# A change to a kernel

A Trainium2 kernel in raw Bass. Each change is traced through the code before it is run; then its result is given, and at the end why.

## The inputs

From the reference program:

~~~python
D_MODEL = 1024
BATCH = 1
SEQ = 1024
DEPTH = 1
DEC_BATCH = 8
DEC_SEQ = 1
PAST_LEN = 256
PAGE_SIZE = 128
N_HEADS = 8
HEAD_DIM = 64
V_DIM = 2 * HEAD_DIM
QK_WIDTH = N_HEADS * 2 * HEAD_DIM
ATTN_WIDTH = N_HEADS * V_DIM
ROPE_THETA = 10000.0
Q_BLOCK = 128
POOL_WINDOWS = (2, 4, 8, 16)
POOL_GROUPS = len(POOL_WINDOWS)
POOL_GROUP_DIM = 128
POOL_WIDTH = POOL_GROUPS * POOL_GROUP_DIM
POOL_OUT_DIM = D_MODEL // POOL_GROUPS
POOL_BUF = max(POOL_WINDOWS) - 1
N_BRANCHES = 2
IN_COLS = 2 * QK_WIDTH + ATTN_WIDTH + POOL_WIDTH + N_BRANCHES * D_MODEL
N_GROUPS = 4
EXPERTS_PER_GROUP = 4
N_EXPERTS = N_GROUPS * EXPERTS_PER_GROUP
TOP_K_IN_GROUP = 2
EXPERT_FF = D_MODEL // 4
LN_EPS = 1e-5
SUBLN_EPS = 1e-5
N_MOD = 6
kernel_name = "hybrid_pool_diffattn_hmoe_decode_step"
~~~

The reference program's inputs, by name, type and shape:

~~~text
x_prompt: float32 [1, 1024, 1024]
x_sample: float32 [8, 1, 1024]
cache_k: float32 [1, 20, 128, 8, 2, 64]
cache_v: float32 [1, 20, 128, 8, 128]
state_pool: float32 [1, 8, 15, 512]
page_table: int32 [8, 2]
c_prompt: float32 [1, 1024]
c_sample: float32 [8, 1024]
w_ada: float32 [1, 1024, 6144]
b_ada: float32 [1, 6144]
w_in: float32 [1, 1024, 5632]
lambda_q1: float32 [1, 64]
lambda_k1: float32 [1, 64]
lambda_q2: float32 [1, 64]
lambda_k2: float32 [1, 64]
subln_g: float32 [1, 128]
w_pool: float32 [1, 4, 128, 256]
pool_scale: float32 [1, 1024]
w_out: float32 [1, 1024, 1024]
ln1_g: float32 [1, 1024]
ln1_b: float32 [1, 1024]
w_group: float32 [1, 1024, 4]
b_group: float32 [1, 4]
w_router: float32 [1, 1024, 16]
b_router: float32 [1, 16]
w_e_gate: float32 [1, 16, 1024, 256]
w_e_up: float32 [1, 16, 1024, 256]
w_e_down: float32 [1, 16, 256, 1024]
ln2_g: float32 [1, 1024]
ln2_b: float32 [1, 1024]
~~~

## The kernel

This version passes the check below. Parts that the changes do not touch are left out, as marked.

~~~python
from contextlib import ExitStack
import numpy as np
import concourse.bass as bass
from concourse import mybir
F32 = mybir.dt.float32
F32R = mybir.dt.float32r
BF16 = mybir.dt.bfloat16
I32 = mybir.dt.int32
U32 = mybir.dt.uint32
ALU = mybir.AluOpType
ACT = mybir.ActivationFunctionType
AX = mybir.AxisListType
P = 128
D = 1024
KC = D // P
SEQ = 1024
NS = 8
T = SEQ + NS
PIECE = T // 3
NT = SEQ // P
H = 8
# ... lines 22 to 36 left out
SLOT_TILES = (2 * T + NE * (P - 1)) // P
# ... lines 38 to 42 left out
for _n, _w in (("ident", 128), ("mask", 128), ("tri", 128), ("half", 2), ("delta", 64), ("coef_a", 1), ("coef_b", 1),
# ... lines 44 to 47 left out
def constants():
# ... lines 49 to 53 left out
    put("ident", np.eye(P))
# ... lines 55 to 72 left out
    pos = np.concatenate([np.arange(SEQ), np.full(NS, PAST)]).astype(np.float32)
# ... lines 74 to 76 left out
class Event:
    def __init__(self, sem, per, first=0):
        self.sem, self.per, self.first = sem, per, first
    def wait(self, eng, h, k):
        eng.wait_ge(self.sem, h * self.per + (self.first + k + 1))
    def wait_first(self, eng, k):
        eng.wait_ge(self.sem, k + 1)
class Chain:
    def __init__(self, eng, sem):
        self.eng, self.sem, self.base, self.n = eng, sem, 0, 0
# ... lines 87 to 90 left out
    def loop(self, start, end, per):
        chain = self
        class _Loop:
            def __enter__(self):
                self.before = chain.n
                self.cm = chain.eng.Fori(start, end)
# ... lines 97 to 99 left out
            def __exit__(self, *a):
                r = self.cm.__exit__(*a)
                used = chain.n - self.before
                assert used == per or a[0], ("chained instructions in a turn", used)
# ... lines 104 to 109 left out
def _build(nc, ctx, I, O):
    def sb(name, shape, dt):
        return ctx.enter_context(nc.sbuf_tensor(name, shape, dt))
    def sem(name):
        return ctx.enter_context(nc.semaphore(name))
# ... lines 115 to 119 left out
    F = sb("F", [P, NF], F32)
# ... lines 121 to 127 left out
        def take(self, n, *dims):
            a = self.t[:, self.at:self.at + n]
            self.at += n
            assert self.at <= self.size, (self.at, self.size)
            if len(dims) == 2:
                a = a.rearrange("p (a b) -> p a b", a=dims[0])
            if len(dims) == 3:
                a = a.rearrange("p (a b c) -> p a b c", a=dims[0], b=dims[1])
            return a
# ... lines 137 to 139 left out
    ident, ones = const("ident"), const("ones")
    S = ctx.enter_context(nc.psum_tensor("S", [P, 2048], F32))
    TB = [ctx.enter_context(nc.psum_tensor(f"T{i}", [P, 512], F32)) for i in range(2)]
    OB = ctx.enter_context(nc.psum_tensor("OB", [P, 512], F32))
    PB = ctx.enter_context(nc.psum_tensor("PB", [P, 512], F32))
# ... lines 145 to 158 left out
    qs = smp.take(8)
    ks = smp.take(8)
# ... lines 161 to 169 left out
    pool_d = dram("pool_d", [8, P, T])
    mg_d = dram("mg_d", [8, P, T])
    x1_d = dram("x1_d", [T, D])
    h2_d = dram("h2_d", [T, D])
# ... lines 174 to 192 left out
    def apart(eng):
        eng.sem_inc(waits_apart, 1)
    v_chain, a_chain = sem("vector_chain"), sem("scalar_chain")
    f = Pool_(F, NF)
    cossin = f.take(2 * T, 2, T)
# ... lines 198 to 209 left out
    hT = [r.take(KC * T, KC, T) for _ in range(2)]
    whl = [[r.take(KC * P, KC, P) for _ in range(2)] for _ in range(2)]
# ... lines 212 to 226 left out
    f.take(2 * T)
    ubuf = f.take(16 + T)
    sA = f.take(16 + SEQ)
    sB = f.take(16 + SEQ)
    pooled = f.take(T)
    poolo = [f.take(T) for _ in range(2)]
# ... lines 233 to 235 left out
    wp32 = f.take(256)
    upo = f.take(128)
    uso = f.take(128)
    wraw = [f.take(KC * P, KC, P) for _ in range(2)]
    r1 = Pool_(R, NR)
    r1.at = r_heads
    plr = [r1.take(T) for _ in range(2)]
    wpr = [r1.take(256) for _ in range(2)]
    w_landed = [sem(f"w_landed{i}") for i in range(2)]
# ... lines 245 to 251 stand in the diff
    stT_ready, stT_copied = sem("stT_ready"), sem("stT_copied")
    pool_split, pool_ready, pool_out = sem("pool_split"), sem("pool_ready"), sem("pool_out")
    pool_st = [sem(f"pool_st{i}") for i in range(2)]
    uT_ready, uT_copied, u_st = sem("uT_ready"), sem("uT_copied"), sem("u_st")
    state_st = sem("state_st")
    pl_hi = sem("pl_hi")
    pooled_done = sem("pooled_done")
    wp_landed = sem("wp_landed")
    f = Pool_(F, NF)
    f.take(2 * T)
    cosT, sinT = cossin[:, 0, :], cossin[:, 1, :]
    Pr = f.take(2 * SEQ, 2, SEQ)
    Wt = f.take(2 * SEQ, 2, SEQ)
    q32, k32, v32 = f.take(T), f.take(T), f.take(T)
    gate = [f.take(T) for _ in range(2)]
    poolc = f.take(T)
    O32 = f.take(T)
    kout = f.take(SEQ, 8, P)
    vt32 = f.take(SEQ, 8, P)
    KV = f.take(16 * P, 16, P)
    wraw2 = [f.take(KC * P, KC, P) for _ in range(2)]
    swp = f.take(PIECE)
    kso, vso = f.take(P), f.take(P)
    ps32 = f.take(PAST + 2)
    os32 = f.take(P)
    W8 = f.take(128, 16, 8)
    sq = Pr[:, :, :].rearrange("p a b -> p (a b)")[:, 0:T]
    rst = Wt[:, :, :].rearrange("p a b -> p (a b)")[:, 0:T]
    Bd = O32[:, 0:1024].rearrange("p (b f) -> p b f", b=8)
    r2 = Pool_(R, NR)
    r2.at = r_heads
    qhl = [r2.take(2 * SEQ, 2, SEQ) for _ in range(2)]
    khl = [r2.take(SEQ) for _ in range(2)]
    vhl = [r2.take(SEQ, 8, P) for _ in range(2)]
    wt = [[r2.take(512, 2, 256) for _ in range(2)] for _ in range(2)]
    def ev(name, per, first=0):
        return Event(sem(name), per, first)
    s_ready, smax, exp_done, comb = ev("s_ready", 8), ev("smax", 8), ev("exp_done", 8), ev("comb", 8)
    t_ready, wt_hi, wt_lo, pv_done = ev("t_ready", 10), ev("wt_hi", 10), ev("wt_lo", 10), ev("pv_done", 10)
    o_copied = ev("o_copied", 4)
    kt_ready, kt_copied = ev("kt_ready", 5), ev("kt_copied", 5)
# ... lines 293 to 298 stand in the diff
    merged = ev("merged", 2)
    k_landed, v_landed = sem("kpages_landed"), sem("vpages_landed")
    poolc_landed = sem("poolc_landed")
    mg_st = sem("merged_stored")
    kout_st, vout_st, kvs_st = sem("kout_stored"), sem("vout_stored"), sem("kvs_stored")
    qzero = sem("qzero")
    f = Pool_(F, NF)
    wo32 = f.take(4096, 4, D)
    mt32 = [f.take(D, KC, P) for _ in range(2)]
# ... lines 308 to 389 left out
    def landed_value(h, c):
        if c % 2 == 0:
            return h * 48 + 16 * (2 + c // 2 + 1)
        return h * 32 + 16 * (2 + c // 2 + 1)
# ... lines 394 to 396 left out
    def _(sp):
        with nc.allow_non_contiguous_dma(reason="small tables by feature"):
# ... lines 399 to 406 left out
            for n in range(8):
                ada(n, n % 2, n, n - 1 if n >= 2 else None)
                if n == 1:
# ... lines 410 to 412 left out
                    sp.dma_start(cossin, I["rope"]).then_inc(ld_small, 16)
# ... lines 414 to 418 left out
            with sp.Fori(0, (NADA - 8) // 2) as i:
# ... lines 420 to 423 left out
            def wchunk(col, b, landed):
                sp.dma_start(wraw[b], w_in[:, :, bass.ds(col, P)]).then_inc(w_landed[b], 16)
            sp.dma_start(stt[0:120, :], I["state_pool"][0].rearrange("b r c -> (b r) c")).then_inc(ld_pool, 16)
            for g in range(4):
                if g >= 2:
                    w_hi.wait_first(sp, g - 2)
                    w_lo.wait_first(sp, g - 2)
# ... lines 431 to 440 left out
            def chunk(h, c):
                before = -1 if c == 0 else c - 2 if c > 1 else -2
                w_lo.wait(sp, h, before)
                w_hi.wait(sp, h, before)
                col = h * P + COLS[c]
                sp.dma_start(wraw2[c % 2], w_in[:, :, bass.ds(col, P)]).then_inc(w_landed[c % 2], 16)
            def pages(h, table, landed):
                apart(sp)
# ... lines 449 to 452 left out
            def step(h, nxt, first):
                if nxt:
                    chunk(h + 1, 0)
                if not first:
                    os_ready.wait(sp, h, -1)
                pages(h, ck, k_landed)
                if nxt:
                    chunk(h + 1, 1)
                if not first:
                    sp.wait_ge(mg_st, h * 16)
                sp.dma_start(poolc, pool_d[bass.ds(h, 1), :, :].rearrange("a p n -> (a p) n")).then_inc(poolc_landed, 16)
                sT_done.wait(sp, h, 0)
                pages(h, cv, v_landed)
                if nxt:
# ... lines 467 to 471 left out
            with sp.Fori(1, H - 1) as h:
                step(h, True, False)
            step(H - 1, False, False)
            sp.wait_ge(mg_st, 16 * H)
# ... lines 476 to 499 left out
            with sp.Fori(1, NT // 2) as i:
# ... lines 501 to 512 left out
            def experts(n, b, later):
                if later is not None:
                    sp.wait_ge(xg_landed[b], later)
                    apart(sp)
# ... lines 517 to 531 left out
            with sp.Fori(1, SLOT_TILES // 2) as i:
# ... lines 533 to 550 left out
    def _(pe):
        mm, tr = nc.tensor.matmul, nc.tensor.transpose
# ... lines 553 to 558 left out
        for k in range(KC):
            last = tr(TB[0][:, 9 * k:9 * k + 9], crow[0:9, k * P:(k + 1) * P], ident[0:9, 0:9])
# ... lines 561 to 569 left out
        for n in range(8):
# ... lines 571 to 574 left out
            for q in range(2):
                last = tr(TB[1][:, 9 * q:9 * q + 9], modrow[n % 2][0:9, q * P:(q + 1) * P], ident[0:9, 0:9])
            last.then_inc(modT_done, 1)
        with pe.Fori(0, (NADA - 8) // 2) as i:
# ... lines 579 to 582 left out
        for k in range(KC):
            for q in range(2):
# ... lines 585 to 587 left out
                for t in range(4):
                    last = tr(TB[n % 2][:, t * P:(t + 1) * P], xr[:, 4 * q + t, k * P:(k + 1) * P], ident)
                last.then_inc(xT_done, 1)
        for k in range(KC):
            last = tr(OB[:, NS * k:NS * k + NS], xr[0:NS, NT, k * P:(k + 1) * P], ident[0:NS, 0:NS])
        last.then_inc(xT_done, 1)
        stage_end(pe, 0)
        def piece(b, s):
            for k in range(KC):
                last = mm3(PB[:, 0:PIECE], [w[:, k, :] for w in whl[b]],
                           [x[:, k, s * PIECE:(s + 1) * PIECE] for x in hT], start=(k == 0), stop=(k == KC - 1))
            return last
        pe.wait_ge(ld_pool, 16)
        for g in range(4):
            last = tr(TB[0][:, 120 * g:120 * g + 120], stt[0:120, g * P:(g + 1) * P], ident[0:120, 0:120])
        last.then_inc(stT_ready, 1)
        pe.wait_ge(stT_copied, 1)
        for g in range(4):
            w_hi.wait_first(pe, g)
            w_lo.wait_first(pe, g)
            for s in range(3):
                if 3 * g + s:
                    piece_copied.wait_first(pe, 3 * g + s - 1)
                piece(g % 2, s).then_inc(piece_ready.sem, 1)
            piece_copied.wait_first(pe, 3 * g + 2)
            if g:
                pe.wait_ge(uT_copied, 2 * g)
            tr(OB[0:BUF, 0:P], ubuf[:, 16 + SEQ - BUF:16 + SEQ], ident)
            tr(OB[0:NS, P:2 * P], ubuf[:, 16 + SEQ:16 + T], ident).then_inc(uT_ready, 1)
            pe.wait_ge(pool_split, 2 * (g + 1))
            pe.wait_ge(pl_hi, 2 * (g + 1))
            for c in range(2):
                for s in range(3):
                    n = 6 * g + 3 * c + s
                    if n >= 2:
                        pe.wait_ge(pool_out, n - 1)
                    mm3(TB[n % 2][:, 0:PIECE], [w[:, c * P:(c + 1) * P] for w in wpr],
                        [x[:, s * PIECE:(s + 1) * PIECE] for x in plr]).then_inc(pool_ready, 1)
        stage_end(pe, 1)
        def proj(h, n):
            c = n // 3
# ... lines 629 to 645 stand in the diff
                src = (k32, v32)[n // 2]
                for t in range(4):
                    last = tr(TB[n % 2][:, t * P:(t + 1) * P], src[:, (4 * (n % 2) + t) * P:(4 * (n % 2) + t + 1) * P], ident)
            else:
                tr(TB[0][0:NS, 0:P], k32[:, SEQ:T], ident)
                last = tr(TB[0][0:NS, P:2 * P], v32[:, SEQ:T], ident)
            last.then_inc(kt_ready.sem, 1)
        def scores(h, i):
            L = (i + 1) * P
            for m in range(2):
                for a in range(0, L, 512):
                    n = max(min(512, L - a), 256)
                    out = S[:, m * SEQ + a:m * SEQ + a + n]
                    q, k = [x[:, m, i * P:(i + 1) * P] for x in qhl], [x[:, a:a + n] for x in khl]
                    mm(out, q[0], k[1], start=True, stop=False)
                    mm(out, q[1], k[0], start=False, stop=False)
                    if a + 512 >= L:
# ... lines 663 to 675 stand in the diff
                    w8_done.wait(pe, h, 0)
                elif n == 6:
                    osT_copied.wait(pe, h, 0)
                if n >= 2:
                    wt_lo.wait(pe, h, n - 2)
                for j in range(2):
                    for t in range(2):
                        last = tr(TB[n % 2][:, (2 * j + t) * P:(2 * j + t + 1) * P],
                                  Wt[:, t, (2 * g + j) * P:(2 * g + j + 1) * P], ident)
                last.then_inc(t_ready.sem, 1)
            def product(g):
                n = at + g
                wt_hi.wait(pe, h, n)
                wt_lo.wait(pe, h, n)
                if g == 0 and p > 0:
                    o_copied.wait(pe, h, p - 1)
                for j in range(2):
# ... lines 693 to 704 stand in the diff
            if not first:
                ln_done.wait(pe, h, -1)
            scores(h, 0)
            kt_copied.wait(pe, h, 4)
            bd_done.wait(pe, h, 0)
            for b in range(2):
                last = mm(TB[b][:, :], ones, Bd[:, 4 * b:4 * b + 4, :], start=True, stop=True)
            last.then_inc(qbc_ready.sem, 1)
# ... lines 713 to 719 stand in the diff
                    v_lo.wait(pe, h, 0)
# ... lines 721 to 730 stand in the diff
                        tr(TB[1][0:16, j * P:(j + 1) * P], sT[:, j, :], ident)
                    mm(TB[1][0:16, PAST:PAST + 1], sE[:, :, :], ones[:, 0:1], start=True, stop=True).then_inc(sT_ready.sem, 1)
                if i == 4:
                    pn_done.wait(pe, h, 0)
                    wt_lo.wait(pe, h, 1)
                    apart(pe)
                    for j in range(2):
                        tr(TB[1][:, j * 16:j * 16 + 16], ps32[0:16, j * P:(j + 1) * P], ident[0:16, 0:16])
                    mm(TB[1][0:NS, 32:33], const("sel")[0:16, :], ps32[0:16, PAST:PAST + 1], start=True, stop=True)\
                        .then_inc(pnT_ready.sem, 1)
                if i == 6:
                    w8_done.wait(pe, h, 0)
                    wt_lo.wait(pe, h, 4)
                    pe.wait_ge(v_landed, (h + 1) * 256)
# ... lines 745 to 754 stand in the diff
                kv_rows(h + 1, 1)
            exp_done.wait(pe, h, 7)
            sq_done.wait(pe, h, 0)
            for s in range(3):
                mm(Sb[s][:, 0:PIECE], ones, sq[:, s * PIECE:(s + 1) * PIECE], start=True, stop=True).then_inc(ms_ready.sem, 1)
            if nxt:
                proj(h + 1, 9)
                kv_rows(h + 1, 2)
                kv_rows(h + 1, 3)
# ... lines 764 to 774 left out
        with pe.Fori(1, H - 1) as h:
            step(h, True, False)
        step(H - 1, False, False)
# ... lines 778 to 791 left out
        def router(n, b, rows):
# ... lines 793 to 795 left out
            for k in range(KC):
                last = tr(TB[k // 4][:, (k % 4) * P:(k % 4) * P + rows], h2t[b][0:rows, k * P:(k + 1) * P], ident[0:rows, 0:rows])
# ... lines 798 to 801 left out
            for k in range(KC):
                last = mm(PB[0:rows, 0:20], h2T[:, k, 0:rows], wrgv[:, k, :], start=(k == 0), stop=(k == KC - 1))
# ... lines 804 to 807 left out
        with pe.Fori(1, NT // 2) as i:
# ... lines 809 to 819 left out
        def turn_rows(n, b, landed, later):
# ... lines 821 to 823 left out
            for k in range(KC):
                last = tr(TB[k // 4][:, (k % 4) * P:(k % 4 + 1) * P], xg[b][:, k * P:(k + 1) * P], ident)
# ... lines 826 to 840 left out
        def turn_act(n, later):
# ... lines 842 to 844 left out
            for c in range(2):
                last = tr(PB[:, c * P:(c + 1) * P], av[:, c * P:(c + 1) * P], ident)
# ... lines 847 to 859 left out
        def tile4(n, b, landed, before, more=True):
# ... lines 861 to 870 left out
        with pe.Fori(1, SLOT_TILES // 2 - 1) as i:
# ... lines 872 to 879 left out
    def _(act):
        A = Chain(act, a_chain)
        def sig(ins, event, h, k):
            ins.then_inc(event.sem, 1)
            event.wait(act, h, k)
        def act_(out, in_, func=ACT.Copy, **kw):
            return nc.scalar.activation(out, in_, func, **kw)
# ... lines 887 to 893 left out
        with act.Fori(0, (NADA - 8) // 2) as i:
# ... lines 895 to 901 left out
        act_(hT[0][:, :, SEQ:T], hs32).then_inc(h_hi, 1)
# ... lines 903 to 908 left out
        for g in range(4):
            act.wait_ge(w_landed[g % 2], 16 * (g // 2 + 1))
            if g >= 2:
                piece_ready.wait_first(act, 3 * (g - 2) + 2)
            act_(whl[g % 2][0], wraw[g % 2]).then_inc(w_hi.sem, 1)
# ... lines 914 to 921 left out
            for s in range(3):
                piece_ready.wait_first(act, 3 * g + s)
                act_(ubuf[:, 16 + s * PIECE:16 + (s + 1) * PIECE], PB[:, 0:PIECE]).then_inc(piece_copied.sem, 1)
# ... lines 925 to 934 left out
            for c in range(2):
# ... lines 936 to 938 left out
                for s in range(3):
                    n = 3 * ch + s
                    act.wait_ge(pool_ready, n + 1)
                    act_(poolo[c][:, s * PIECE:(s + 1) * PIECE], TB[n % 2][:, 0:PIECE], ACT.Copy, scale=pscale[:, ch:ch + 1])\
                        .then_inc(pool_out, 1)
                act.wait_ge(pool_out, 3 * ch + 3)
                act.dma_start(pool_d[ch], poolo[c]).then_inc(pool_st[c], 16)
        stage_end(act, 1)
        def split(h, c):
            act.wait_ge(w_landed[c % 2], landed_value(h, c))
            if c == 0:
                piece_ready.wait(act, h, -1)
            elif c == 1:
                piece_ready.wait(act, h, -4 if not isinstance(h, int) or h else -1)
# ... lines 953 to 975 stand in the diff
                act.wait_ge(kout_st, h * 16)
                act.wait_ge(vout_st, h * 16)
                act.wait_ge(kvs_st, h * 32)
            if n < 4:
                dst = (kout, vt32)[n // 2]
                sig(act_(dst[:, 4 * (n % 2):4 * (n % 2) + 4, :], TB[n % 2][:, :].rearrange("p (a b) -> p a b", a=4)), kt_copied, h, n)
            if n == 1:
                act.dma_start(nk_p[0, :, :, bass.ds(h, 1), :].rearrange("p t a d -> p t (a d)"), kout).then_inc(kout_st, 16)
            if n == 3:
                act.dma_start(nv_p[0, :, :, bass.ds(h, 1), :].rearrange("p t a d -> p t (a d)"), vt32).then_inc(vout_st, 16)
            if n == 4:
                A(act_(kso[0:NS, :], TB[0][0:NS, 0:P]))
                sig(act_(vso[0:NS, :], TB[0][0:NS, P:2 * P]), kt_copied, h, 4)
                act.dma_start(nk_s[0, :, bass.ds(h, 1), :].rearrange("b a d -> b (a d)"), kso[0:NS, :]).then_inc(kvs_st, 16)
                act.dma_start(nv_s[0, :, bass.ds(h, 1), :].rearrange("b a d -> b (a d)"), vso[0:NS, :]).then_inc(kvs_st, 16)
        def operands_qk(h, first):
            if not first:
                s_ready.wait(act, h, -1)
            piece_rope.wait(act, h, 5)
            A(act_(qhl[0][0:HD, 0, :], q32[0:HD, 0:SEQ]))
            A(act_(qhl[0][HD:P, 1, :], q32[HD:P, 0:SEQ]))
            sig(act_(khl[0], k32[:, 0:SEQ]), qk_hi, h, 0)
        def operands_v(h, first):
            if not first:
                pv_done.wait(act, h, -1)
            sig(act_(vhl[0], vt32), v_hi, h, 0)
        def exps(h, i):
            L = (i + 1) * P
# ... lines 1004 to 1024 stand in the diff
                        split(h + 1, 1)
# ... lines 1026 to 1038 stand in the diff
                    sT_ready.wait(act, h, 0)
                    sig(act_(ps32[0:16, 0:PAST + 1], TB[1][0:16, 0:PAST + 1], ACT.Exp, scale=SCALE, bias=snm[0:16, :], accum_out=sss[0:16, :]), sexp_done, h, 0)
                if i == 3 and nxt:
                    split(h + 1, 2)
# ... lines 1043 to 1053 stand in the diff
                rows(h + 1, 0)
                rows(h + 1, 1)
            for s in range(3):
                ms_ready.wait(act, h, s)
                t_ready.wait(act, h, 9)
                sig(act_(rst[:, s * PIECE:(s + 1) * PIECE], Sb[s][:, 0:PIECE], ACT.Ln, scale=1.0 / P, bias=const("eps")), ln_done, h, s)
            sig(act_(rst, rst, ACT.Exp, scale=-0.5), rst_done, h, 0)
            if nxt:
                merged.wait(act, h, 0)
                take(h + 1, 9)
                rows(h + 1, 2)
                rows(h + 1, 3)
                split(h + 1, 4)
                take(h + 1, 10)
# ... lines 1068 to 1073 stand in the diff
                for n in range(12, 15):
                    take(h + 1, n)
# ... lines 1076 to 1082 stand in the diff
        act.wait_ge(qzero, 4)
        operands_qk(0, True)
        operands_v(0, True)
# ... lines 1086 to 1092 stand in the diff
            step(h, True, False)
        step(H - 1, False, False)
        act.wait_ge(kout_st, 16 * H)
        act.wait_ge(vout_st, 16 * H)
        act.wait_ge(kvs_st, 32 * H)
        stage_end(act, 2)
        for q in range(2):
            act.wait_ge(wo_landed, 16 * (q + 1))
            act_(wo[0][:, 4 * q:4 * q + 4, :], wo32).then_inc(wo_hi, 1)
# ... lines 1102 to 1106 left out
        def norm3(n, b, rows):
# ... lines 1108 to 1116 left out
            A(act_(h2T[:, 0:4, 0:rows], TB[0][:, :].rearrange("p (a b) -> p a b", a=4)[:, :, 0:rows]))
# ... lines 1118 to 1121 left out
        with A.loop(1, NT // 2, 2) as i:
# ... lines 1123 to 1136 left out
        def gate_up_hi(n, b, landed):
            act.wait_ge(e_landed[b], landed)
            for q in range(2):
                k = slice(4 * q, 4 * q + 4)
# ... lines 1141 to 1154 left out
        def act_hi(n, later):
# ... lines 1156 to 1158 left out
            act_(aT[0], PB[:, 0:FF].rearrange("p (a b) -> p a b", a=2)).then_inc(avT_hi, 1)
# ... lines 1160 to 1169 left out
        def tile4(n, b, i, before, more=True):
# ... lines 1171 to 1186 left out
        with act.Fori(1, SLOT_TILES // 2 - 1) as i:
# ... lines 1188 to 1202 left out
    def _(dve):
        V = Chain(dve, v_chain)
        TT, TS, STT = nc.vector.tensor_tensor, nc.vector.tensor_scalar, nc.vector.scalar_tensor_tensor
        def sig(ins, event, h, k):
            ins.then_inc(event.sem, 1)
            event.wait(dve, h, k)
# ... lines 1209 to 1217 left out
        V(nc.vector.tensor_copy(identb[:, :], ident))
# ... lines 1219 to 1233 left out
        with dve.Fori(0, (NADA - 8) // 2) as i:
            for b in range(2):
                ada_rows(i * 2 + (8 + b), b, i * 16 + 64)
        def h_rest(n):
            k, q = n // 2, n % 2
            cols = slice(512 * q, 512 * q + 512)
            dve.wait_ge(h_hi, n + 1)
            mark(TT(hT[1][:, k, cols], h32[n % 2], hT[0][:, k, cols].bitcast(F32), ALU.subtract), h_lo, n + 1)
# ... lines 1242 to 1252 left out
        V(TT(hT[1][:, :, SEQ:T], hs32, hT[0][:, :, SEQ:T].bitcast(F32), ALU.subtract))
# ... lines 1254 to 1258 left out
        V(TT(neglam, lamt[:, 1:2], lamt[:, 0:1], ALU.subtract))
        V(TS(neglam, neglam, LAM_INIT, None, ALU.subtract))
# ... lines 1261 to 1269 left out
        for g, win in enumerate(WIN):
            dve.wait_ge(w_landed[g % 2], 16 * (g // 2 + 1))
            w_hi.wait_first(dve, g)
            TT(whl[g % 2][1], wraw[g % 2], whl[g % 2][0].bitcast(F32), ALU.subtract).then_inc(w_lo.sem, 1)
            w_lo.wait_first(dve, g)
            dve.wait_ge(pl_hi, 2 * g + 1)
            mark(TT(wpr[1], wp32, wpr[0].bitcast(F32), ALU.subtract), pool_split, 2 * g + 1)
            piece_copied.wait_first(dve, 3 * g + 2)
            cur = ubuf
            for l in range(g + 1):
                w, dst = 1 << l, (sA, sB)[l % 2]
                V(TT(dst[:, 16:16 + SEQ], cur[:, 16:16 + SEQ], cur[:, 16 - w:16 - w + SEQ], ALU.add))
                cur = dst
            V(TT(cur[:, 16:32], cur[:, 16:32], const("corr")[:, 16 * g:16 * g + 16], ALU.mult))
            V(STT(out=pooled[:, 0:SEQ], in0=cur[:, 16:16 + SEQ], scalar=1.0 / win, in1=ubuf[:, 16:16 + SEQ], op0=ALU.mult, op1=ALU.subtract))
            V(rsum(ssum, stall[:, g, :].rearrange("p (b r) -> p b r", b=NS)[:, :, 16 - win:BUF]))
            us = ubuf[:, 16 + SEQ:16 + T]
            V(TT(ssum, ssum, us, ALU.add))
            mark(STT(out=pooled[:, SEQ:T], in0=ssum, scalar=1.0 / win, in1=us, op0=ALU.mult, op1=ALU.subtract), pooled_done, g + 1)
# ... lines 1289 to 1317 stand in the diff
        def sample_queries(h):
            sig(TT(Bd, ident.rearrange("p (o f) -> p o f", o=1).to_broadcast([P, 8, P]),
                   qs.rearrange("p (b o) -> p b o", o=1).to_broadcast([P, 8, P]), ALU.mult), bd_done, h, 0)
        def maxima(h, i):
            L = (i + 1) * P
            s_ready.wait(dve, h, i)
            V(rmax(nmax, S[:, :].rearrange("p (m n) -> p m n", m=2)[:, :, 0:L]))
            sig(TS(nmax, nmax, -SCALE, None, ALU.mult), smax, h, i)
        def combine(h, i):
            L = (i + 1) * P
            exp_done.wait(dve, h, i)
            V(nc.vector.reciprocal(resum, esum))
            V(TT(resum[:, 1:2], resum[:, 1:2], neglam, ALU.mult))
            if i % 2 == 0:
                p = i // 2
                if p:
                    t_ready.wait(dve, h, p * (p + 1) // 2 - 1)
                V(nc.vector.memset(Wt[:, 0, L:L + P], 0.0))
# ... lines 1336 to 1355 stand in the diff
            V(TT(qs, qs, ks, ALU.mult))
            sig(TT(sE, qs.rearrange("p (b o) -> p b o", o=1).to_broadcast([P, 8, 2]),
                   const("half").rearrange("p (o m) -> p o m", o=1).to_broadcast([P, 8, 2]), ALU.mult), sT_done, h, 0)
        def page_max(h):
            sT_ready.wait(dve, h, 0)
            V(rmax(snm[0:16, :], TB[1][0:16, 0:PAST + 1]))
            sig(TS(snm[0:16, :], snm[0:16, :], -SCALE, None, ALU.mult), smx_done, h, 0)
        def page_weights(h):
            sexp_done.wait(dve, h, 0)
            V(nc.vector.reciprocal(srs[0:16, :], sss[0:16, :]))
            V(TT(srs[0:16, :], srs[0:16, :], coef[0:16, :], ALU.mult))
            sig(TS(ps32[0:16, 0:PAST + 1], ps32[0:16, 0:PAST + 1], srs[0:16, :], None, ALU.mult), pn_done, h, 0)
        def page_columns(h):
# ... lines 1369 to 1373 left out
            sig(TS(dgw[0:NS, :], ident[0:NS, 0:NS], TB[1][0:NS, 32:33], None, ALU.mult), w8_done, h, 0)
        def merge_gates(h):
            sq_done.wait(dve, h, 0)
            osT_copied.wait(dve, h, 0)
            piece_copied.wait(dve, h, 8)
            dve.wait_ge(poolc_landed, (h + 1) * 16)
            V(STT(out=O32, in0=O32, scalar=sublng, in1=gate[1], op0=ALU.mult, op1=ALU.mult))
            sig(TT(poolc, poolc, gate[0], ALU.mult), merged, h, 0)
        def merge(h):
            rst_done.wait(dve, h, 0)
            V(TT(O32, O32, rst, ALU.mult))
# ... lines 1385 to 1438 stand in the diff
        with V.loop(1, H - 1, V.n - n_v) as h:
            step(h, True)
        step(H - 1, False)
        stage_end(dve, 2)
        for q in range(2):
            dve.wait_ge(wo_hi, q + 1)
            mark(TT(wo[1][:, 4 * q:4 * q + 4, :], wo32, wo[0][:, 4 * q:4 * q + 4, :].bitcast(F32), ALU.subtract), wo_lo, q + 1)
        dve.wait_ge(tab_landed, 16 * 9)
        V(TS(g1b, g1b, 1.0, None, ALU.add))
        V(TS(sc2b, sc2b, 1.0, None, ALU.add))
        V(nc.vector.memset(rlv, 0.0))
        def m_rest(n, b, rows, later):
# ... lines 1451 to 1453 left out
            mark(TT(mhl[b][1][:, :, 0:rows], mt32[b][:, :, 0:rows], mhl[b][0][:, :, 0:rows].bitcast(F32), ALU.subtract), m_lo, n + 1)
        def layer_norm(y, rows, var, std, n, gain, bias, out):
            for q in range(2):
                V(nc.vector.bn_stats(stat[0:rows, q, :], y[0:rows, 512 * q:512 * q + 512]))
            apart(dve)
# ... lines 1459 to 1461 left out
            V(TS(y[0:rows, :], y[0:rows, :], mv[0:rows, 0:1], rstd1[0:rows, :], ALU.subtract, ALU.mult))
# ... lines 1463 to 1475 left out
        def logits(n, rows):
            dve.wait_ge(rl_ready, n + 1)
            mark(TT(rlv[0:rows, bass.ds(n, 1), :].rearrange("p a n -> p (a n)"), PB[0:rows, 0:20], brg[0:rows, :], ALU.add), rl_used, n + 1)
# ... lines 1479 to 1517 left out
        mark(TT(rt36[1], gl, bc(r9[0], 4), ALU.subtract), route_exp, 1)
# ... lines 1519 to 1525 left out
        V(STT(out=esel, in0=oh1, scalar=-BIG, in1=esel, op0=ALU.mult, op1=ALU.add))
        first_max(esel, r9[3], slotf[:, :, 0:4], oh2)
        mark(TT(r9[3], r9[3], r9[2], ALU.subtract), route_exp, 2)
# ... lines 1529 to 1563 left out
        def gate_lo(n, b):
            for q in range(2):
                k = slice(4 * q, 4 * q + 4)
                dve.wait_ge(g_hi, n * 4 + (2 * q + 1))
                TT(gu[b][1][:, k, 0:FF], raw_g[b][:, k, :], gu[b][0][:, k, 0:FF].bitcast(F32), ALU.subtract).then_inc(g_lo, 1)
# ... lines 1569 to 1573 left out
        def act_lo(n):
            dve.wait_ge(avT_hi, n + 1)
            TT(aT[1], PB[:, 0:FF].rearrange("p (a b) -> p a b", a=2), aT[0].bitcast(F32), ALU.subtract).then_inc(avT_lo, 1)
        def rows_lo(n, b):
            for q in range(2):
                dve.wait_ge(hg_hi, n * 2 + (q + 1))
                TT(hg[b][1][:, 4 * q:4 * q + 4, :], TB[q][:, :].rearrange("p (a b) -> p a b", a=4),
                   hg[b][0][:, 4 * q:4 * q + 4, :].bitcast(F32), ALU.subtract).then_inc(hg_lo, 1)
        def down_lo(n, b):
            for c in range(2):
                dve.wait_ge(dn_hi, n * 2 + (c + 1))
                TT(dn[b][1][:, c, :], raw_d[b][:, c, :], dn[b][0][:, c, :].bitcast(F32), ALU.subtract).then_inc(dn_lo, 1)
        def tile4(n, b, before, more=True):
# ... lines 1587 to 1598 left out
        with dve.Fori(1, SLOT_TILES // 2 - 1) as i:
# ... lines 1600 to 1613 left out
            V(TS(m5[0:rows, :], ya[b][0:rows, :], w1c[0:rows, t:t + 1], None, ALU.mult))
            V(STT(out=m5[0:rows, :], in0=yb[b][0:rows, :], scalar=w2c[0:rows, t:t + 1], in1=m5[0:rows, :], op0=ALU.mult, op1=ALU.add))
            V(TT(m5[0:rows, :], m5[0:rows, :], g2b[0:rows, :], ALU.mult))
            dve.wait_ge(x5_landed[b], 16 * (t // 2 + 1))
            mark(STT(out=m5[0:rows, :], in0=x5[b][0:rows, :], scalar=ALPHA, in1=m5[0:rows, :], op0=ALU.mult, op1=ALU.add), m5_used, t + 1)
            if t >= 2:
                dve.wait_ge(out_st[b], 16 * (t // 2))
            mark(layer_norm(m5, rows, var_done, std_done, NT + 1 + t, l2g, l2b, o5[b]), out_ready, t + 1)
    @block.gpsimd
# ... lines 1623 to 1628 stand in the diff
        pool.wait_ge(zero_done, 1)
        pool.dma_start(tok_d.rearrange("(p n) o -> p (n o)", p=P), tokz.bitcast(U32)).then_inc(zero_st, 16)
        pool.wait_ge(zero_st, 16)
        pool.wait_ge(slots_done, 1)
        for t in range(NT + 1):
            rows = P if t < NT else NS
            for c in range(2):
                nc.gpsimd.indirect_dma_start(
                    out=tok_d, out_offset=bass.IndirectOffsetOnAxis(ap=slot[c][0:rows, t:t + 1], axis=0),
                    in_=toku[0:rows, t:t + 1], in_offset=None).then_inc(tok_st, 16)
        stage_end(pool, 3)
        def gather(n, b, landed, later):
            pool.wait_ge(idx_landed[b], landed)
            if later:
                pool.wait_ge(xgT_ready, n * 2 - 2)
                apart(pool)
# ... lines 1645 to 1647 left out
        def up_lo(n, b):
            for q in range(2):
                k = slice(4 * q, 4 * q + 4)
                pool.wait_ge(g_hi, n * 4 + (2 * q + 2))
                nc.gpsimd.tensor_tensor(gu[b][1][:, k, FF:2 * FF], raw_u[b][:, k, :], gu[b][0][:, k, FF:2 * FF].bitcast(F32), ALU.subtract)\
# ... lines 1653 to 1658 left out
        with pool.Fori(1, SLOT_TILES // 2 - 1) as i:
# ... lines 1660 to 1666 left out
        for t in range(NT + 1):
# ... lines 1668 to 1670 left out
            for c, dst in enumerate((ya, yb)):
                nc.gpsimd.indirect_dma_start(
                    out=dst[b][0:rows, :], out_offset=None, in_=y_d,
# ... lines 1674 to 1678 left out
OUTS = [(1, SEQ, D), (NS, 1, D), (1, 1, SEQ, H, 2, HD), (1, 1, SEQ, H, P), (1, 1, BUF, 512),
        (1, NS, 1, H, 2, HD), (1, NS, 1, H, P), (1, NS, BUF, 512)]
def kernel(**inputs):
# ... lines 1682 to 1685 left out
    cst, rope = constants()
    for name in INS + ["cst", "rope"]:
        a = np.ascontiguousarray(cst if name == "cst" else rope if name == "rope" else inputs[name])
        arrays[f"in_{name}"] = a
        ins[name] = nc.dram_tensor(f"in_{name}", a.shape, mybir.dt.from_np(a.dtype), kind="ExternalInput").ap()
# ... lines 1691 to 1694 left out
~~~

## The check

Each version is built for the chip and then run in the instruction-level simulator with its race detector on. The run must end, and the outputs must be finite and agree with the reference within bounds. A version can fail by a data race, a semaphore race, a deadlock, NaN or inf, wrong values, a read of memory that it has not written, or a refusal by the build. The simulator fills memory that was never written with NaN and refuses most reads of bytes that still belong to an earlier tile. The race detector takes semaphore waits and drains, with what follows from them, as order. Queue order serves between TensorE's matmuls and transposes, except in the row-tile case below; on another engine it does not order a compute instruction's write after an earlier compute instruction's read, whatever the distance. It also counts as data races, when nothing orders them, two engines on one PSUM bank and 32-partition quadrant, reads included; two matmuls from different row tiles of one tiling mode into one bank and quadrant; and two Pool instructions in which different Q7 cores both read or both write the same 16 partitions, the cores being counted from each operand's start partition. A wait on an engine's compute instruction covers its earlier compute instructions. Most reads of SBUF or PSUM bytes last written under another tensor's name are refused, padding included.

## Change 1, to the kernel above

~~~diff
--- before.py
+++ after.py
@@ -245,7 +245,7 @@
     w_hi = Event(sem("w_hi"), 5, 4)
     w_lo = Event(sem("w_lo"), 5, 4)
     piece_ready = Event(sem("piece_ready"), 15, 12)
-    piece_copied = Event(sem("piece_copied"), 9, 12)
+    piece_copied = Event(sem("piece_copied"), 15, 12)
     piece_rope = Event(sem("piece_rope"), 6)
     swap_done = Event(sem("swap_done"), 6)
     ld_pool = sem("ld_pool")
@@ -293,6 +293,7 @@
     qk_hi, qk_lo, v_hi, v_lo = ev("qk_hi", 1), ev("qk_lo", 1), ev("v_hi", 1), ev("v_lo", 1)
     bd_done, qbc_ready, sT_done, sT_ready = ev("bd_done", 1), ev("qbc_ready", 1), ev("sT_done", 1), ev("sT_ready", 1)
     smx_done, sexp_done, pn_done = ev("smx_done", 1), ev("sexp_done", 1), ev("pn_done", 1)
+    qbc_used = ev("qbc_used", 2)
     pnT_ready, w8_done, os_ready, os_copied = ev("pnT_ready", 1), ev("w8_done", 1), ev("os_ready", 1), ev("os_copied", 1)
     osT_ready, osT_copied = ev("osT_ready", 1), ev("osT_copied", 1)
     sq_done, ms_ready, ln_done, rst_done = ev("sq_done", 1), ev("ms_ready", 3), ev("ln_done", 3), ev("rst_done", 1)
@@ -629,17 +630,12 @@
             if n % 3 == 0:
                 w_hi.wait(pe, h, c)
                 w_lo.wait(pe, h, c)
-            if n == 0:
-                piece_copied.wait(pe, h, -1)
-            elif n <= 6:
-                piece_rope.wait(pe, h, n - 1)
-            else:
-                piece_copied.wait(pe, h, n - 7)
+            piece_copied.wait(pe, h, n - 1)
             piece(c % 2, n % 3).then_inc(piece_ready.sem, 1)
         def kv_rows(h, n):
             if n == 0:
                 piece_rope.wait(pe, h, 5)
-                piece_copied.wait(pe, h, 2)
+                piece_copied.wait(pe, h, 8)
             if n >= 2:
                 kt_copied.wait(pe, h, n - 2)
             if n < 4:
@@ -663,13 +659,13 @@
                         mm(S[:, m * SEQ + i * P:m * SEQ + L], identb[:, :], maskb[:, :], start=False, stop=False)
                     last = mm(out, q[0], k[0], start=False, stop=True)
             last.then_inc(s_ready.sem, 1)
-        def groups(h, i):
+        def groups(h, i, part):
             p = i // 2
             at = p * (p + 1) // 2
             def turn(g):
                 n = at + g
                 if n == 0:
-                    sT_done.wait(pe, h, 0)
+                    qbc_used.wait(pe, h, 1)
                 elif n == 1:
                     sexp_done.wait(pe, h, 0)
                 elif n == 3:
@@ -693,12 +689,18 @@
                     last = mm3(OB[:, 0:256], [v[:, 2 * g + j, :] for v in vhl], [w[:, j, :] for w in wt[n % 2]],
                                start=(g == 0 and j == 0), stop=(g == p and j == 1))
                 last.then_inc(pv_done.sem, 1)
-            comb.wait(pe, h, i)
-            turn(0)
-            for g in range(1, p + 1):
-                turn(g)
-                product(g - 1)
-            product(p)
+            if part == 0:
+                comb.wait(pe, h, i)
+                turn(0)
+                if p:
+                    turn(1)
+            else:
+                for g in range(p + 1):
+                    if g >= 2:
+                        turn(g)
+                    if g >= 2 or g == 1:
+                        product(g - 1)
+                product(p)
         def step(h, nxt, first):
             qk_hi.wait(pe, h, 0)
             qk_lo.wait(pe, h, 0)
@@ -713,7 +715,12 @@
             for i in range(8):
                 if nxt:
                     proj(h + 1, i)
-                    if i == 7:
+                if i == 7:
+                    os_copied.wait(pe, h, 0)
+                    apart(pe)
+                    tr(TB[0][:, 0:NS], os32[0:NS, :], ident[0:NS, 0:NS]).then_inc(osT_ready.sem, 1)
+                    groups(h, 7, 0)
+                    if nxt:
                         proj(h + 1, 8)
                 if i == 2:
                     v_hi.wait(pe, h, 0)
@@ -721,10 +728,12 @@
                     if not first:
                         o_copied.wait(pe, h, -1)
                 if i % 2 == 0 and i:
-                    groups(h, i - 1)
+                    groups(h, i - 1, 1)
                 if i < 7:
                     exp_done.wait(pe, h, i)
                     scores(h, i + 1)
+                    if i % 2:
+                        groups(h, i, 0)
                 if i == 2:
                     sT_done.wait(pe, h, 0)
                     for j in range(2):
@@ -745,10 +754,7 @@
                     for n in range(16):
                         mm(TB[0][0:NS, 0:P], W8[:, n, :], KV[:, n, :], start=(n == 0), stop=False)
                     mm(TB[0][0:NS, 0:P], dgw[0:NS, :], vso[0:NS, :], start=False, stop=True).then_inc(os_ready.sem, 1)
-            os_copied.wait(pe, h, 0)
-            apart(pe)
-            tr(TB[0][:, 0:NS], os32[0:NS, :], ident[0:NS, 0:NS]).then_inc(osT_ready.sem, 1)
-            groups(h, 7)
+            groups(h, 7, 1)
             if nxt:
                 wt_lo.wait(pe, h, 9)
                 kv_rows(h + 1, 0)
@@ -953,23 +959,29 @@
             else:
                 piece_ready.wait(act, h, 3 * (c - 2) + 2)
             sig(act_(whl[c % 2][0], wraw2[c % 2]), w_hi, h, c)
-        def take(h, n):
+        def take(h, n, first=False):
+            if not first:
+                if n == 0:
+                    qk_lo.wait(act, h, -1)
+                if n == 3:
+                    kt_ready.wait(act, h, -1)
             piece_ready.wait(act, h, n)
-            s = n % 3
-            cols = slice(s * PIECE, (s + 1) * PIECE)
+            cols = slice((n % 3) * PIECE, (n % 3 + 1) * PIECE)
             if n < 6:
+                dst = (q32, k32)[n // 3][:, cols]
+                sig(act_(dst, PB[:, 0:PIECE]), piece_copied, h, n)
                 if n:
                     piece_rope.wait(act, h, n - 1)
                 for g, src in enumerate((1, 0, 3, 2)):
-                    last = act_(swp[32 * g:32 * g + 32, :], PB[32 * src:32 * src + 32, 0:PIECE])
+                    last = act_(swp[32 * g:32 * g + 32, :], dst[32 * src:32 * src + 32, :])
                     if g == 3:
                         sig(last, swap_done, h, n)
                     else:
                         A(last)
             elif n < 9:
-                sig(act_(v32[:, cols], PB[:, 0:PIECE]), piece_copied, h, n - 6)
+                sig(act_(v32[:, cols], PB[:, 0:PIECE]), piece_copied, h, n)
             else:
-                sig(act_(gate[(n - 9) // 3][:, cols], PB[:, 0:PIECE], ACT.Sigmoid), piece_copied, h, n - 6)
+                sig(act_(gate[(n - 9) // 3][:, cols], PB[:, 0:PIECE], ACT.Sigmoid), piece_copied, h, n)
         def rows(h, n, first=False):
             kt_ready.wait(act, h, n)
             if n == 0 and not first:
@@ -1004,21 +1016,23 @@
             smax.wait(act, h, i)
             A(act_(Pr[:, 0, 0:L], S[:, 0:L], ACT.Exp, scale=SCALE, bias=nmax[:, 0:1], accum_out=esum[:, 0:1]))
             sig(act_(Pr[:, 1, 0:L], S[:, SEQ:SEQ + L], ACT.Exp, scale=SCALE, bias=nmax[:, 1:2], accum_out=esum[:, 1:2]), exp_done, h, i)
-        def groups(h, i):
+        def groups(h, i, part):
             p = i // 2
             at = p * (p + 1) // 2
-            for g in range(p + 1):
+            for g in (range(min(p + 1, 2)) if part == 0 else range(2, p + 1)):
                 n = at + g
                 t_ready.wait(act, h, n)
                 if n >= 2:
                     pv_done.wait(act, h, n - 2)
                 sig(act_(wt[n % 2][0], TB[n % 2][:, :].rearrange("p (a b) -> p a b", a=2)), wt_hi, h, n)
+            if part == 0:
+                return
             pv_done.wait(act, h, at + p)
             sig(act_(O32[:, 256 * p:256 * p + 256], OB[:, 0:256]), o_copied, h, p)
         def step(h, nxt, first):
-            exps(h, 0)
             if nxt:
                 split(h + 1, 0)
+            exps(h, 0)
             for i in range(8):
                 if nxt:
                     if i == 1:
@@ -1026,13 +1040,19 @@
                     if i == 6:
                         split(h + 1, 3)
                     take(h + 1, i)
-                    if i == 7:
+                if i == 7:
+                    osT_ready.wait(act, h, 0)
+                    sig(act_(O32[:, SEQ:T], TB[0][:, 0:NS]), osT_copied, h, 0)
+                    groups(h, 7, 0)
+                    if nxt:
                         take(h + 1, 8)
                 if i == 2:
                     qbc_ready.wait(act, h, 0)
                 if i % 2 == 0 and i:
-                    groups(h, i - 1)
+                    groups(h, i - 1, 1)
                 if i < 7:
+                    if i % 2:
+                        groups(h, i, 0)
                     exps(h, i + 1)
                 if i == 2:
                     smx_done.wait(act, h, 0)
@@ -1043,11 +1063,7 @@
                 if i == 6:
                     os_ready.wait(act, h, 0)
                     sig(act_(os32[0:NS, :], TB[0][0:NS, 0:P]), os_copied, h, 0)
-            osT_ready.wait(act, h, 0)
-            sig(act_(O32[:, SEQ:T], TB[0][:, 0:NS]), osT_copied, h, 0)
-            if nxt:
-                operands_qk(h + 1, False)
-            groups(h, 7)
+            groups(h, 7, 1)
             comb.wait(act, h, 7)
             sig(act_(sq, O32, ACT.Square), sq_done, h, 0)
             if nxt:
@@ -1068,6 +1084,7 @@
                 rows(h + 1, 4)
                 operands_v(h + 1, False)
                 take(h + 1, 11)
+                operands_qk(h + 1, False)
             merged.wait(act, h, 1)
             act.dma_start(mg_d[bass.ds(h, 1), :, :].rearrange("a p n -> (a p) n"), poolc).then_inc(mg_st, 16)
             if nxt:
@@ -1076,7 +1093,7 @@
         for n in range(9):
             if n % 3 == 0:
                 split(0, n // 3)
-            take(0, n)
+            take(0, n, True)
         split(0, 3)
         for n in range(5):
             rows(0, n, True)
@@ -1086,7 +1103,7 @@
         for n in range(9, 15):
             if n == 10:
                 split(0, 4)
-            take(0, n)
+            take(0, n, True)
         n_a = A.n
         step(0, True, True)
         with A.loop(1, H - 1, A.n - n_a) as h:
@@ -1289,29 +1306,21 @@
             dve.wait_ge(pl_hi, 2 * g + 2)
             mark(TT(plr[1], pooled, plr[0].bitcast(F32), ALU.subtract), pool_split, 2 * g + 2)
         stage_end(dve, 1)
-        def split(h, c):
-            dve.wait_ge(w_landed[c % 2], landed_value(h, c))
-            w_hi.wait(dve, h, c)
-            sig(TT(whl[c % 2][1], wraw2[c % 2], whl[c % 2][0].bitcast(F32), ALU.subtract), w_lo, h, c)
-        def rope(h, n, first):
-            if not first:
-                if n == 0:
-                    qk_hi.wait(dve, h, -1)
-                if n == 3:
-                    kt_ready.wait(dve, h, -1)
+        def rope(h, n):
             cols = slice((n % 3) * PIECE, (n % 3 + 1) * PIECE)
             dst = (q32, k32)[n // 3][:, cols]
+            piece_copied.wait(dve, h, n)
+            V(TT(dst, dst, cosT[:, cols], ALU.mult))
             swap_done.wait(dve, h, n)
-            V(TT(dst, PB[:, 0:PIECE], cosT[:, cols], ALU.mult))
             V(TT(swp, swp, sinT[:, cols], ALU.mult))
             sig(TT(dst, dst, swp, ALU.add), piece_rope, h, n)
         def operands_qk(h):
             qk_hi.wait(dve, h, 0)
             V(TT(qhl[1][0:HD, 0, :], q32[0:HD, 0:SEQ], qhl[0][0:HD, 0, :].bitcast(F32), ALU.subtract))
             V(TT(qhl[1][HD:P, 1, :], q32[HD:P, 0:SEQ], qhl[0][HD:P, 1, :].bitcast(F32), ALU.subtract))
-            sig(TT(khl[1], k32[:, 0:SEQ], khl[0].bitcast(F32), ALU.subtract), qk_lo, h, 0)
             V(nc.vector.tensor_copy(qs, q32[:, SEQ:T]))
             V(nc.vector.tensor_copy(ks, k32[:, SEQ:T]))
+            sig(TT(khl[1], k32[:, 0:SEQ], khl[0].bitcast(F32), ALU.subtract), qk_lo, h, 0)
         def operands_v(h):
             v_hi.wait(dve, h, 0)
             sig(TT(vhl[1], vt32, vhl[0].bitcast(F32), ALU.subtract), v_lo, h, 0)
@@ -1336,20 +1345,21 @@
             w = Wt[:, i % 2, 0:L]
             V(TS(w, Pr[:, 0, 0:L], resum[:, 0:1], None, ALU.mult))
             sig(STT(out=w, in0=Pr[:, 1, 0:L], scalar=resum[:, 1:2], in1=w, op0=ALU.mult, op1=ALU.add), comb, h, i)
-        def groups(h, i):
+        def groups(h, i, part):
             p = i // 2
             at = p * (p + 1) // 2
-            for g in range(p + 1):
+            for g in (range(min(p + 1, 2)) if part == 0 else range(2, p + 1)):
                 n = at + g
                 wt_hi.wait(dve, h, n)
                 sig(TT(wt[n % 2][1], TB[n % 2][:, :].rearrange("p (a b) -> p a b", a=2), wt[n % 2][0].bitcast(F32), ALU.subtract), wt_lo, h, n)
-        def page_scores(h):
+        def page_products(h):
             qbc_ready.wait(dve, h, 0)
             dve.wait_ge(k_landed, (h + 1) * 256)
             for q in range(2):
                 kv = KV[:, 8 * q:8 * q + 8, :].rearrange("p (b j) f -> p b j f", j=2)
                 qb = TB[q][:, :].rearrange("p (b o f) -> p b o f", b=4, o=1).to_broadcast([P, 4, 2, P])
-                V(TT(kv, kv, qb, ALU.mult))
+                sig(TT(kv, kv, qb, ALU.mult), qbc_used, h, q)
+        def page_scores(h):
             for j in range(PAGES):
                 V(rsum(sT[:, j, :].rearrange("p (b m) -> p b m", m=2),
                        KV.rearrange("p (b j) (m d) -> p b j m d", j=2, m=2)[:, :, j]))
@@ -1385,54 +1395,43 @@
             sig(TT(poolc, poolc, O32, ALU.add), merged, h, 1)
         def step(h, nxt):
             maxima(h, 0)
-            if nxt:
-                split(h + 1, 0)
             for i in range(8):
-                if nxt:
-                    if i == 1:
-                        split(h + 1, 1)
-                    if i == 6:
-                        split(h + 1, 3)
                 if i % 2 == 0 and i:
-                    groups(h, i - 1)
+                    groups(h, i - 1, 1)
                 combine(h, i)
+                if i == 7:
+                    groups(h, 7, 0)
                 if i < 6 and nxt:
-                    rope(h + 1, i, False)
+                    rope(h + 1, i)
                 if i < 7:
                     maxima(h, i + 1)
+                    if i % 2:
+                        groups(h, i, 0)
                 if i == 0:
+                    page_products(h)
+                if i == 1:
                     page_scores(h)
                 if i == 2:
                     page_max(h)
                 if i == 3:
                     page_weights(h)
-                    if nxt:
-                        split(h + 1, 2)
                 if i == 4:
                     page_columns(h)
-            if nxt:
-                operands_qk(h + 1)
-            groups(h, 7)
+            groups(h, 7, 1)
             merge_gates(h)
             merge(h)
             if nxt:
-                split(h + 1, 4)
                 operands_v(h + 1)
                 sample_queries(h + 1)
+                operands_qk(h + 1)
         for q in range(2):
             nc.vector.memset(qhl[q][HD:P, 0, :].bitcast(F32), 0.0).then_inc(qzero, 1)
             nc.vector.memset(qhl[q][0:HD, 1, :].bitcast(F32), 0.0).then_inc(qzero, 1)
         dve.wait_ge(qzero, 4)
-        split(0, 0)
         for n in range(6):
-            if n == 3:
-                split(0, 1)
-            rope(0, n, True)
-        split(0, 2)
-        split(0, 3)
+            rope(0, n)
         operands_qk(0)
         operands_v(0)
-        split(0, 4)
         sample_queries(0)
         n_v = V.n
         step(0, True)
@@ -1623,6 +1622,17 @@
     def _(pool):
         stage_end(pool, 0)
         stage_end(pool, 1)
+        def split(h, c):
+            pool.wait_ge(w_landed[c % 2], landed_value(h, c))
+            w_hi.wait(pool, h, c)
+            nc.gpsimd.tensor_tensor(whl[c % 2][1], wraw2[c % 2], whl[c % 2][0].bitcast(F32), ALU.subtract).then_inc(w_lo.sem, 1)
+        for c in range(5):
+            split(0, c)
+        for c in range(5):
+            split(1, c)
+        with pool.Fori(1, H - 1) as h:
+            for c in range(5):
+                split(h + 1, c)
         stage_end(pool, 2)
         pool.wait_ge(wo_lo, 2)
         nc.gpsimd.memset(tokz, 0.0).then_inc(zero_done, 1)
~~~

### Trace

**Step 1, the hunks in order.**
- `piece_copied` goes from 9 to 15 increments per head.
- `qbc_used` is new, 2 per head.
- PE `proj` waits for `piece_copied` n-1 at every n. `kv_rows` waits for index 8.
- PE `groups` is split into part 0 (up to two turns) and part 1. Turn n == 0 waits `qbc_used`. It touches TB[0], TB[1], Wt, wt and OB.
- PE `step` moves the osT transpose to i == 7, and part 0 to odd i.
- ACT `take` copies PB to q32/k32, then builds `swp` from that SBUF copy.
- ACT `groups` and `step` are reordered. `operands_qk(h + 1)` moves to the end.
- DVE loses `split`. `rope` multiplies q32/k32 in place. `operands_qk` copies qs and ks before its last increment.
- DVE `page_scores` is split, with `page_products` at i == 0. The end of `step` is reordered, and the prologue is trimmed.
- Pool gains `split` on whl[..][1] and wraw2, incrementing `w_lo`.

**Step 2, `piece_copied` arithmetic.** Stage 1 gives 4 × 3 = 12 increments, matching `first` = 12. `take` now signals once for each of n = 0..14, which is 15. PE at head 0, n = 0 waits for 0 + 12 + (-1) + 1 = 12, already met. At head 1, n = 0 it waits for 27, the value after head 0's n = 14. `kv_rows` index 8 is the last v piece. The old index 8 meant n = 14, and `merge_gates` still waits `piece_copied.wait(dve, h, 8)`. Could it read the gates too early? It first waits `sq_done.wait(dve, h, 0)`. Head h's gate takes precede that Square on ACT, each with its own completion wait, so `sq_done` covers them.

**Step 3, Pool `split`.** Its operands are all in SBUF with one start partition, and its inputs are fp32, so GpSimd can take them. It waits `w_landed` and `w_hi`, then increments `w_lo`. Could it overwrite whl[c % 2][1] while PE still reads it? ACT issues the high half only after `piece_ready.wait(act, h, 3 * (c - 2) + 2)` or the c = 0 and c = 1 waits, and Pool waits for that `w_hi`. wraw2 is refilled only after SP's `w_lo.wait` and `w_hi.wait`. The trips are heads 0 and 1 unrolled, then h = 1..6 giving heads 2..7, so 8 × 5 increments. Stage 1's DVE increments lie before `stage_end(pool, 1)`. Nothing wrong appears here.

**Step 4, `take` and `rope` at head 0, n = 0.** ACT runs:
- `sig(act_(dst, PB[:, 0:PIECE]), piece_copied, h, n)`, raising the semaphore to 13;
- four copies `act_(swp[32 * g:32 * g + 32, :], dst[32 * src:32 * src + 32, :])`, which read all 128 partitions of q32[:, 0:344];
- `swap_done` only on the fourth copy.

DVE runs:
- `piece_copied.wait(dve, h, n)`, met at 13;
- `V(TT(dst, dst, cosT[:, cols], ALU.mult))`, which writes q32[:, 0:344];
- `swap_done.wait(dve, h, n)`, only after that.

Does anything order the DVE write after ACT's four reads? The only ACT event DVE has waited for is `piece_copied` 13, which precedes those reads. ACT does not wait for DVE between them: `piece_rope.wait(act, h, n - 1)` is skipped at n = 0 and names the previous piece otherwise. The old code wrote dst from PB after `swap_done`, and the swap read PB, so this in-place pair is new.

The accesses are therefore unordered on identical bytes, at every n < 6 of every head. The ACT copies could also pick up values already multiplied by the cosine, so the rotated values could be wrong too. A middle trip, n = 3, has the same shape on k32[:, 0:344].

**Step 5, other hazards of `take`.** For q32 being overwritten at the next head, `qk_lo.wait(act, h, -1)` covers DVE's reads, with qs and ks now copied before that increment. For k32 and v32, `kt_ready.wait(act, h, -1)` covers PE's transposes. swp at n = 0 is protected from the previous head's rope by the same `qk_lo`. These close.

**Step 6, TB and wt slots.**
- i = 1, part 0: turn n = 0 on TB[0] after `qbc_used` index 1, so both multiplies have read TB.
- i = 2: product 0, then the sT transposes into TB[1].
- i = 3: n = 1 on TB[1] after `sexp_done`, n = 2 on TB[0] after `wt_lo` 0. ACT's n = 2 waits `pv_done` 0, issued at i = 2.
- i = 4: products 1 and 2, then the pnT transposes after `wt_lo` 1.
- i = 5: n = 3 after `w8_done`, n = 4 after `wt_lo` 2.
- i = 6: product 3, turn 5, products 4 and 5, then `os` in TB[0] after `wt_lo` 4.
- i = 7: n = 6 after `osT_copied`, n = 7 after `wt_lo` 5; part 1 gives n = 8, 9.

DVE's `combine(h, 6)` waits `t_ready` 5, which PE issues before needing anything from that combine. On odd i, DVE does `maxima(h, i + 1)` before its groups, while ACT does groups before `exps`, and PE issues scores before the turns. No cycle shows.

**Step 7, the end of DVE `step`.** The new order is `operands_v(h + 1)`, `sample_queries(h + 1)`, `operands_qk(h + 1)`. `sample_queries` builds Bd from qs, and qs for head h + 1 is written inside `operands_qk(h + 1)`. What does qs hold at that point? It holds head h's product from `V(TT(qs, qs, ks, ALU.mult))`. So head 1's Bd is the diagonal of head 0's q·k product, and its page scores come out wrong. The prologue keeps the right order, so head 0 escapes. This is a second fault, finite and certain, and it appears from head 1.

**Step 8, weighing.** Step 4's unordered access is met at the first rope of head 0, before any head-1 value exists, and no wait closes it on any schedule. Step 7's stale qs would give wrong values later and only at the output comparison. PE's banks, the Pool split and the counts held up. The forecast is that the race detector stops the version on q32 between ACT's swap copies and DVE's in-place cosine multiply.

Verdict before the run: it fails with a data race (chance of passing: 2 in 100).

### Result

The version failed with a data race.

~~~text
RaceCondition: Single-core race (core 0)
READ(F) without proper synchronization with prior op WRITE(F) which is DVE instruction #132, but this READ is only synchronized with DVE instructions through #127.
Prior Instruction I-7628 : DVE TensorTensor wait:S[piece_copied]>=13 out=[dt.float32@F_set+6160:[[20700, 128], [1, 344]]] in=[dt.float32@F_set+6160:[[20700, 128], [1, 344]], dt.float32@F_set:[[20700, 128], [1, 344]]] op=AluOpType.mult  update:S[vector_chain]++1
Current Instruction I-5888 : ACT Activation wait:S[piece_copied]>=13 out=[dt.float32@F_set+19528:[[20700, 32], [1, 344]]] in=[dt.float32@F_set+668560:[[20700, 32], [1, 344]], 0, 1, 0] func=ActivationFunctionType.Copy  update:S[scalar_chain]++1
~~~

## Trying a fix

Step 4 found this: the message's cosine multiply, DVE I-7628 writing F+6160, meets a swap copy of ACT, I-5888. `rope` must wait `swap_done` before that write, keeping PB's early release. Step 7's stale `qs` needs `operands_qk` before `sample_queries`, as in the prologue.

~~~diff
--- before.py
+++ after.py
@@ -1311,6 +1311,6 @@
             dst = (q32, k32)[n // 3][:, cols]
             piece_copied.wait(dve, h, n)
+            swap_done.wait(dve, h, n)
             V(TT(dst, dst, cosT[:, cols], ALU.mult))
-            swap_done.wait(dve, h, n)
             V(TT(swp, swp, sinT[:, cols], ALU.mult))
             sig(TT(dst, dst, swp, ALU.add), piece_rope, h, n)
@@ -1423,6 +1423,6 @@
             if nxt:
                 operands_v(h + 1)
+                operands_qk(h + 1)
                 sample_queries(h + 1)
-                operands_qk(h + 1)
         for q in range(2):
             nc.vector.memset(qhl[q][HD:P, 0, :].bitcast(F32), 0.0).then_inc(qzero, 1)
~~~

`swap_done` follows all four ACT reads, and ACT needs only the previous `piece_rope` to reach it, so the wait closes the race without a cycle. `sample_queries` then reads the new `qs`; `qk_hi` needs nothing from `bd_done`, and O32 is free after `merge`. No count or space changes. The remaining risk is a fault in the reordered `groups` turns or the Pool `split` that the early stop hid. Chance of passing: 82 in 100.

The patched version passed the check.

The run confirms that no race or wrong value stops the patched version, which was not run on a chip. The patch cures the order in `rope` and gives up overlapping the cosine multiply with the swap copies. Moving `sample_queries` was not tested alone. "ACT needs only the previous `piece_rope`" is false: `take` also waits `piece_ready`, and outside the prologue `qk_lo` at n = 0 and `kt_ready` at n = 3. That `qk_hi` needs nothing from `bd_done` rests in part on PE lines left out, 764 to 774, where the pieces of head h + 1 after index 9 are issued; the pass shows that no deadlock followed.

## Why change 1 failed

The rule comes from the check and the code: a wait orders only what its increment covers, and ACT's copies into `swp` are issued after the `piece_copied` increment that DVE waited for. Before the change the swap read PB, and DVE wrote dst only after `swap_done`.

A chip could get wrong values: a swap copy could read values already multiplied by the cosine. The Trainium skill's architecture page calls unsynchronised concurrent access to the same memory a real hazard. Not run on a chip.

The trace in hindsight. The forecast was right, and step 4 decided it: the race detector stopped the version at the first rope of head 0, on the pair which that step had set against each other.

Step 7's second fault, stale qs in `sample_queries(h + 1)`, is real in the printed code, but the first run stopped before its values could count. The patched version puts `operands_qk(h + 1)` before it. It passed, but no run shows that fault by itself. The pass agrees with steps 2, 3, 5 and 6, which found no fault; the first failure did not test them.

To carry over. When one engine writes a buffer, signals, and then reads that buffer again, check that another engine's write to those bytes is ordered after the last of those reads; a wait for the first signal alone does not order it.
